# A change to a kernel

A Trainium2 kernel in Tile. Each change is traced through the code before it is run; then its result is given, and at the end why.

## The inputs

From the reference program:

~~~python
D_MODEL = 1024
BATCH = 1
SEQ = 512
DEPTH = 2
N_MIXERS = 4
EPS = 1e-6
Q_BLOCK = 128
D_FF = 4 * D_MODEL
DSA_HEADS = 8
DSA_HEAD_DIM = D_MODEL // DSA_HEADS
IDX_HEADS = 8
IDX_DIM = 64
TOPK_MAX = 256
DSA_IN = 3 * D_MODEL + IDX_HEADS * IDX_DIM + IDX_DIM + IDX_HEADS
CONV_WIDTH = 31
MLA_HEADS = 16
MLA_Q_LORA = 384
MLA_KV_LORA = 256
MLA_NOPE = 64
MLA_ROPE = 32
MLA_V = 64
ROPE_THETA = 10000.0
MLA_IN = MLA_Q_LORA + MLA_KV_LORA + MLA_ROPE
GDN_HEADS = 8
GDN_DK = 128
GDN_DV = 128
GDN_CONV = 4
GDN_CHUNK = 64
GDN_HK = GDN_HEADS * GDN_DK
GDN_HV = GDN_HEADS * GDN_DV
GDN_IN = 2 * GDN_HK + 2 * GDN_HV + 2 * GDN_HEADS
_first_inputs = first_inputs
_narrow_inputs = first_inputs
N_EVEN = (DEPTH + 1) // 2
N_ODD = DEPTH // 2
NORM_EPS = 1e-6
RG_WIDTH = D_MODEL
RG_HEADS = 8
RG_HEAD_DIM = RG_WIDTH // RG_HEADS
RG_CONV = 4
RG_C = 8.0
RG_CONV_LEFT = 2
SC_WIDTH = D_MODEL
SC_CONV = 3
SC_CONV_LEFT = 1
EVEN_IN = 2 * RG_WIDTH + 4 * SC_WIDTH
EVEN_MIX = RG_WIDTH + SC_WIDTH
def setup_inputs(seed=0):
    out = dict(first_inputs(seed))
    for name, value in second_inputs(seed + 1).items():
        if name != "x":
            out[name + "_2"] = value
    return out
def setup_inputs(seed=0):
    import zlib
    import numpy as np
    out = dict(_drawn_inputs(seed))
    spreads = {}
    factors = {'even_norm_post_2': 2.693,
     'rg_conv_b_2': 8.0,
     'rg_gate_b_2': 8.0,
     'odd_norm_post_2': 3.616,
     'gla_norm_g_2': 3.165}
    for name, (base, spread) in spreads.items():
        noise = np.random.default_rng([zlib.crc32(name.encode()), seed]).standard_normal(out[name].shape)
        drawn = base * np.exp(spread * noise) if base else spread * noise
        out[name] = __import__('jax').numpy.asarray(drawn.astype(out[name].dtype))
    for name, factor in factors.items():
        out[name] = (out[name] * factor).astype(out[name].dtype)
    return out
~~~

## The kernel

This version passes the check below. Parts that the changes do not touch are left out, as marked.

~~~python
from contextlib import ExitStack
import concourse.bass as bass
import concourse.tile as tile
from concourse import mybir
from concourse._compat import with_exitstack
F32 = mybir.dt.float32
F32R = mybir.dt.float32r
U32 = mybir.dt.uint32
AF = mybir.ActivationFunctionType
ALU = mybir.AluOpType
PSUM = bass.MemoryType.PSUM
P = 128
NT = 512
KD = 8
# ... lines 15 to 38 left out
def tile_model(ctx, tc, xT, wall, gwall, vecs, wglr, wdw, dft, out, taps=None):
# ... lines 40 to 44 left out
    const = ctx.enter_context(tc.tile_pool(name="const", bufs=1))
    stage = ctx.enter_context(tc.tile_pool(name="stage", bufs=1))
    ring = ctx.enter_context(tc.tile_pool(name="ring", bufs=1))
    big = ctx.enter_context(tc.tile_pool(name="big", bufs=1))
    ps = ctx.enter_context(tc.tile_pool(name="ps", bufs=1, space=PSUM))
    R = 3
    PAIRS = 2
    RGH, XAB, DCH, HDH, TKH = 0.7, 6, 1.0, 2.0, 1.5
    def psum(tag, name):
        n = {"mm": 3, "a": 2, "b": 2, "c": 1}[tag]
        return ps.tile([P, NT], F32, tag=tag, name=name, bufs=n)
    st = {"split": 0, "dma": 0, "lo": dve, "own": None, "credit": 0.0, "rot": 0}
# ... lines 57 to 60 left out
            t = stage.tile([P, 2048], F32, tag="stg", name="stg", bufs=PAIRS)
# ... lines 62 to 68 left out
    def split_to(i):
        while st["split"] <= min(i, 2 * NPAIR - 1):
# ... lines 71 to 77 left out
            eng = st["lo"]
# ... lines 79 to 89 left out
    bg = []
    def step(n=1.0):
        if n == "all":
            for g in list(bg):
                try:
                    next(g)
                except StopIteration:
                    bg.remove(g)
            return
        st["credit"] += n
        while st["credit"] >= 1.0 and bg:
            st["credit"] -= 1.0
            g = bg.pop(0)
            try:
                next(g)
                bg.insert(st["rot"] if len(bg) >= st["rot"] else len(bg), g)
            except StopIteration:
                st["credit"] += 1.0
        if not bg:
            st["credit"] = 0.0
    def drain():
        while bg:
            step()
    def mac(o, hi, lo, k, w, xh, xl, first, last, ns=slice(0, NT)):
        pe.matmul(o, lhsT=hi[:, w], rhs=xh[:, k, ns], start=first, stop=False)
        pe.matmul(o, lhsT=hi[:, w], rhs=xl[:, k, ns], start=False, stop=False)
        pe.matmul(o, lhsT=lo[:, w], rhs=xh[:, k, ns], start=False, stop=last)
    def chunk(o, xh, xl, hook=0, wt=None, ks=range(KD)):
        hi, lo = wt or weights()
        for k in ks:
            mac(o, hi, lo, k, slice(k * P, (k + 1) * P), xh, xl, k == 0, k == KD - 1)
            if k % 2 and hook:
# ... lines 122 to 136 stand in the diff
            else:
                last.append((k, hi, lo))
        for n in range(8):
            for k, hi, lo in last:
                mac(outs[n], hi, lo, k, slice(n * P, (n + 1) * P), xh, xl, False, k == KD - 1)
    vec = const.tile([P, NVEC], F32, name="vec")
    nc.sync.dma_start(vec, vecs)
    def V(name, i=0, n=1):
        o = VEC[name] + i
        return vec[:, o:o + n]
    warm = const.tile([P, 1], F32, name="warm")
    dve.memset(warm, 0.0)
    act.activation(warm, warm, AF.Copy)
    h = big.tile([P, KD, NT], F32, name="h")
    XH = big.tile([P, KD, NT], F32R, name="XH")
    XL = big.tile([P, KD, NT], F32R, name="XL")
# ... lines 153 to 157 left out
    ident = const.tile([P, P], F32, name="ident")
    dve.memset(ident, 1.0)
    pool.affine_select(ident, ident, pattern=[[-1, P]], compare_op=ALU.is_equal, fill=0.0, base=0, channel_multiplier=1)
    onesc = const.tile([P, 1], F32, name="onesc")
# ... lines 162 to 165 left out
    rs = const.tile([P, NT], F32, name="rs")
    rs2 = const.tile([P, NT], F32, name="rs2")
    sacc = const.tile([P, NT], F32, name="sacc")
    sacc2 = const.tile([P, NT], F32, name="sacc2")
    tmp_pool = [None]
    def tmp(name="t"):
        return tmp_pool[0].tile([P, NT], F32, tag="t", name=name, bufs=tmp_pool[1])
# ... lines 173 to 175 left out
    def add_sq(k, src, acc, scale=1.0):
        if k == 0:
            act.activation(acc, src, AF.Square, scale=scale)
        else:
            t = tmp("sq")
            act.activation(t, src, AF.Square, scale=scale)
            pool.tensor_tensor(out=acc, in0=acc, in1=t, op=ALU.add)
    def prime(func):
        act.activation(warm, warm, func)
    def means(m, acc, col, scale_col):
        for j in range(4):
            for a, src in enumerate(acc):
                pe.matmul(m[:, col + j:col + j + 1], lhsT=src[:, j * P:(j + 1) * P], rhs=scale_col, start=a == 0, stop=a == len(acc) - 1)
    def spread(dst, cols):
        b = psum("c", "spread")
        for j in range(4):
            pe.matmul(b[:, j * P:(j + 1) * P], lhsT=cols[:, j:j + 1].to_broadcast([P, P]), rhs=ident, start=True, stop=True)
        act.activation(dst, b, AF.Copy)
    def small(name):
        return const.tile([P, 4], F32, tag="small", name=name, bufs=6)
    def rsqrt_cols(dst, src):
        s = small("sd")
        n = src.shape[-1]
# ... lines 199 to 211 stand in the diff
    def split(dh, dl, src):
        act.activation(dh, src, AF.Copy)
        dve.tensor_tensor(out=dl, in0=src, in1=dh, op=ALU.subtract)
    def tap(name, src):
        if name in taps:
            nc.sync.dma_start(taps[name], src)
    with ExitStack() as d1:
        dp = d1.enter_context(tc.tile_pool(name="dsa", bufs=1))
        tmp_pool[:] = [dp, 5]
        kT = dp.tile([P, 8, NT], F32, name="kT")
        vS = dp.tile([P, 4, 1024], F32, name="vS")
# ... lines 223 to 230 left out
        for k in range(KD):
            operand(k, V("gmix", k))
            if k == 1:
                split_to(0)
        for k in range(KD):
            add_sq(k, h[:, k, :], sacc)
# ... lines 237 to 243 left out
        first = [psum("mm", "kiwi")]
        chunk(first[0], XH, XL)
        for m in range(4):
            first.append(psum("mm" if m < 2 else "a", "qi"))
# ... lines 248 to 254 stand in the diff
        def prep():
            yield
            act.activation(rT, rc, AF.Copy)
            pt = psum("a", "wiT")
            for j in range(4):
                pe.transpose(pt[:, j * P:(j + 1) * P], kw[:, j * P:(j + 1) * P], ident)
            act.activation(wiT, pt.rearrange("p (j c) -> p j c", j=4)[:, :, 64:72], AF.Copy, scale=8 ** -0.5 * 64 ** -0.5)
# ... lines 262 to 265 left out
            d = tmp("kid")
            dve.tensor_tensor(out=d[0:64], in0=kw[0:64], in1=mu[0:64], op=ALU.subtract)
            sq = tmp("kisq")
# ... lines 269 to 273 left out
            sd = tmp("kisd")
            act.activation(sd[0:64], va[0:64], AF.Sqrt, bias=eps[0:64])
            ri = tmp("kiri")
# ... lines 277 to 309 left out
        bg.extend(index(j) for j in range(1, 4))
# ... lines 311 to 314 left out
        for g in range(2):
            acc = [psum("mm", "v0"), psum("mm", "v1"), psum("a", "v2"), psum("a", "v3")]
# ... lines 317 to 330 left out
        drain()
# ... lines 332 to 337 left out
        def attend():
            units = [(hd, j) for hd in range(8) for j in range(4)]
            live = {}
            onow = {}
            def logits(u):
                hd, j = u
# ... lines 344 to 354 left out
                ri = ap.tile([P, 1], F32, tag="ri", name="ri", bufs=4)
# ... lines 356 to 359 left out
            def transp(u):
                hd, j = u
# ... lines 362 to 368 left out
            def pv(u):
                hd, j = u
# ... lines 371 to 391 left out
        for m in range(8):
# ... lines 393 to 395 left out
            dve.tensor_tensor(out=q, in0=o, in1=rs, op=ALU.mult)
            qh[m] = q
            if m == 0:
                bg.append(attend())
        part = []
        for i in range(3):
            o = psum("mm", "wo")
            wt = weights(2 - i)
            chunk(o, OH, OL, hook=2, wt=wt, ks=range(KD - 2))
            part.append((o, wt))
        for o, wt in part:
            chunk(o, OH, OL, hook=0, wt=wt, ks=range(KD - 2, KD - 1))
        drain()
        for m in range(8):
            if m < 3:
                o, wt = part[m]
                chunk(o, OH, OL, wt=wt, ks=range(KD - 1, KD))
                split_to(cur[0] + m)
            else:
                o = psum("mm", "wo")
                chunk(o, OH, OL)
# ... lines 417 to 423 stand in the diff
            UH = mp.tile([P, KD, NT], F32R, name="UH")
            UL = mp.tile([P, KD, NT], F32R, name="UL")
            acc = mp.tile([P, KD, NT], F32, name="acc")
            for g in range(4):
                for m in range(8):
# ... lines 429 to 435 stand in the diff
                    u = tmp("u")
                    dve.tensor_tensor(out=u, in0=r, in1=r, op=ALU.mult)
                    act.activation(UH[:, m, :], u, AF.Copy)
                    pool.tensor_tensor(out=UL[:, m, :], in0=u, in1=UH[:, m, :], op=ALU.subtract)
                for m in range(8):
                    o = psum("mm", "w2")
                    chunk(o, UH, UL)
                    a = acc[:, m, :]
                    if g == 0:
                        act.activation(a, o, AF.Copy)
                    elif g < 3:
                        dve.tensor_tensor(out=a, in0=o, in1=a, op=ALU.add)
                    else:
                        t = tmp("y")
# ... lines 450 to 457 stand in the diff
        tmp_pool[:] = [cp, 6]
        YH = cp.tile([P, KD, NT], F32R, name="YH")
        YL = cp.tile([P, KD, NT], F32R, name="YL")
# ... lines 461 to 469 left out
        sS = cp.tile([P, NT], F32, name="sS")
        E1 = cp.tile([P, NT], F32, name="E1")
        dsum = cp.tile([P, NT], F32, name="dsum")
        ones512 = cp.tile([P, P], F32, name="ones512")
        pool.memset(ones512, 1.0 / 512)
        def wfreq():
            for _ in range(5):
                yield
            for i in range(2):
                for c in range(2):
                    o = psum("b", "wf")
                    pe.matmul(o[0:NF], lhsT=fw[i], rhs=wn[:, c * 512:(c + 1) * 512], start=True, stop=True)
                    act.activation(Wf[i][:, c * 512:(c + 1) * 512], o[0:NF], AF.Copy)
                    yield
        def centre(m, last=False):
            ym = y[:, m, :]
            dve.tensor_tensor(out=ym, in0=ym, in1=sS, op=ALU.subtract)
            eng = dve if last else pool
            if m == 0:
                act.activation(dsum, ym, AF.Copy)
                act.activation(sacc, ym, AF.Square)
            else:
                eng.tensor_tensor(out=dsum, in0=dsum, in1=ym, op=ALU.add)
                t = tmp("sq")
                act.activation(t, ym, AF.Square)
                eng.tensor_tensor(out=sacc, in0=sacc, in1=t, op=ALU.add)
        def conv(m, u):
            yield
            t = psum("b", "uT")
            for b in range(4):
                pe.transpose(t[:, b * P:(b + 1) * P], u[:, b * P:(b + 1) * P], ident)
            uT = cp.tile([P, NT], F32, tag="uT", name="uT", bufs=1)
            act.activation(uT, t, AF.Copy)
# ... lines 503 to 523 left out
            for b in range(4):
                bb = slice(b * P, (b + 1) * P)
                pe.matmul(o[:, bb], lhsT=pr[0, 0][:, bb], rhs=inv[0], start=True, stop=False)
                pe.matmul(o[:, bb], lhsT=pr[0, 1][:, bb], rhs=inv[1], start=False, stop=True)
            act.activation(y[:, m, :], o, AF.Identity, bias=V("bdw", m))
            yield
            if m < 4:
                if m == 1:
                    pool.tensor_tensor(out=sS, in0=y[:, 0, :], in1=y[:, 1, :], op=ALU.add)
                elif m > 1:
                    pool.tensor_tensor(out=sS, in0=sS, in1=y[:, m, :], op=ALU.add)
                if m == 3:
# ... lines 536 to 539 left out
                    act.activation(sS, c, AF.Copy)
                    for q in range(4):
                        centre(q)
                        yield
            else:
# ... lines 545 to 568 stand in the diff
        means(c1, [dsum], 0, onesc)
        means(c1, [sacc], 4, onesc)
        e1, v = small("e1"), small("v")
        act.activation(e1, c1[:, 0:4], AF.Copy)
        dve.tensor_tensor(out=v, in0=e1, in1=e1, op=ALU.mult)
        dve.tensor_tensor(out=v, in0=c1[:, 4:8], in1=v, op=ALU.subtract)
        rsqrt_cols(rc, v)
        prime(AF.Sigmoid)
        dve.tensor_tensor(out=e1, in0=e1, in1=rc, op=ALU.mult)
# ... lines 578 to 594 stand in the diff
        for m in range(8):
            add_sq(m, h[:, m, :], sacc)
    tap("h3", h)
    gfe = const.tile([P, 8], F32, name="gfe")
    dve.tensor_tensor(out=gfe, in0=V("gfin", 0, 8), in1=V("epre", 0, 8), op=ALU.mult)
    def after_last(m):
# ... lines 601 to 607 stand in the diff
        tmp_pool[:] = [ep, 6]
        sz = ep.tile([P, KD, NT], F32, name="sz")
        yb = ep.tile([P, KD, NT], F32, name="yb")
# ... lines 611 to 614 left out
        gp = e2.enter_context(tc.tile_pool(name="rg", bufs=1))
        def softplus_neg():
            lam = V("rlam", 0, 16)
            al = gp.tile([P, 16], F32, name="al")
            act.activation(al, lam, AF.Abs)
            ex = gp.tile([P, 16], F32, name="ex")
            act.activation(ex, al, AF.Exp, scale=-1.0)
            de = gp.tile([P, 16], F32, name="de")
            dve.tensor_scalar(de, ex, 2.0, None, op0=ALU.add)
            dve.reciprocal(de, de)
            s = gp.tile([P, 16], F32, name="s1")
            dve.tensor_tensor(out=s, in0=ex, in1=de, op=ALU.mult)
            s2 = gp.tile([P, 16], F32, name="s2")
            dve.tensor_tensor(out=s2, in0=s, in1=s, op=ALU.mult)
            pl = gp.tile([P, 16], F32, name="pl")
            dve.memset(pl, 1.0 / 19)
            for n in (17, 15, 13, 11, 9, 7, 5, 3, 1):
                dve.tensor_tensor(out=pl, in0=pl, in1=s2, op=ALU.mult)
                dve.tensor_scalar(pl, pl, 1.0 / n, None, op0=ALU.add)
            dve.tensor_tensor(out=pl, in0=pl, in1=s, op=ALU.mult)
            mn = gp.tile([P, 16], F32, name="mn")
            dve.tensor_scalar(mn, lam, -1.0, 0.0, op0=ALU.mult, op1=ALU.max)
# ... lines 637 to 643 stand in the diff
            rsqrt_cols(rc, m[:, 0:4])
            t, r2 = small("t"), small("r2")
            dve.tensor_tensor(out=t, in0=rc, in1=rc, op=ALU.mult)
# ... lines 647 to 653 stand in the diff
        def gate_split():
            t = gw.pop("st")
            wh = gp.tile([P, 1024], F32R, tag="gwh", name="gwh", bufs=1)
            wl = gp.tile([P, 1024], F32R, tag="gwl", name="gwl", bufs=1)
            act.activation(wh, t, AF.Copy)
            pool.tensor_tensor(out=wl, in0=t, in1=wh, op=ALU.subtract)
            gw["w"] = (wh, wl)
        def gate_load(g):
            t = gp.tile([P, 1024], F32, tag="gst", name="gst", bufs=1)
            nc.sync.dma_start(t, gwall[g])
            gw["st"] = t
        def rg(m):
            while m not in xas:
                yield
            xa = xas.pop(m)
            u = gp.tile([P, NT], F32, tag="ua", name="ua", bufs=2)
            w0 = VEC["rcw"] + m * 4
            dve.tensor_scalar(u, xa[:, 0:NT], vec[:, w0:w0 + 1], V("rcb", m), op0=ALU.mult, op1=ALU.add)
            for k in range(1, 4):
                dve.scalar_tensor_tensor(u, xa[:, k:k + NT], vec[:, w0 + k:w0 + k + 1], u, op0=ALU.mult, op1=ALU.add)
            yield
# ... lines 675 to 680 stand in the diff
            wh, wl = gw["w"]
            for d in range(2):
                for g in range(2):
                    q = (m % 2) * 4 + d * 2 + g
                    w = slice(q * P, (q + 1) * P)
# ... lines 686 to 689 left out
                    s = gp.tile([P, NT], F32, tag="ri", name="ri", bufs=5)
                    act.activation(s, o, AF.Sigmoid, bias=V("rgb", m * 4 + d * 2 + g))
# ... lines 692 to 697 left out
            while m not in zas:
                yield
            sg = tmp("sg")
            act.activation(sg, sz[:, m, :], AF.Sigmoid)
            pool.tensor_tensor(out=sz[:, m, :], in0=sz[:, m, :], in1=sg, op=ALU.mult)
            th, aa, hs = [], [], []
# ... lines 704 to 709 left out
            for d in range(2):
                a = gp.tile([P, NT], F32, tag="aa", name="aa", bufs=2)
                act.activation(a, si[d, 0], AF.Exp, scale=ncx[:, 2 * m + d:2 * m + d + 1])
                act.activation(si[d, 0], a, AF.Square)
                dve.scalar_tensor_tensor(th[d], si[d, 0], 1.0, th[d], op0=ALU.add, op1=ALU.mult)
                aa.append(a)
            yield
            for d in range(2):
                act.activation(th[d], th[d], AF.Sqrt)
                dve.tensor_tensor(out=th[d], in0=si[d, 1], in1=th[d], op=ALU.mult)
                hh = gp.tile([P, NT], F32, tag="hh", name="hh", bufs=2)
                if d == 0:
                    dve.tensor_tensor_scan(hh, aa[d], th[d], 0.0, op0=ALU.mult, op1=ALU.add)
                else:
                    dve.tensor_tensor_scan(hh[:, ::-1], aa[d][:, ::-1], th[d][:, ::-1], 0.0, op0=ALU.mult, op1=ALU.add)
                hs.append(hh)
                yield
            pool.tensor_tensor(out=hs[0], in0=hs[0], in1=hs[1], op=ALU.add)
            pool.tensor_tensor(out=sz[:, m, :], in0=sz[:, m, :], in1=hs[0], op=ALU.mult)
            yield
        gate_load(0)
# ... lines 731 to 746 stand in the diff
            pool.memset(xa[:, 0:2], 0.0)
            pool.memset(xa[:, NT + 2:], 0.0)
            dve.tensor_tensor(out=xa[:, 2:NT + 2], in0=o, in1=rs2, op=ALU.mult)
            xas[m] = xa
            bg.append(rg(m))
        def do_za(m):
            o = psum("mm", "za")
            chunk(o, XH, XL, hook=RGH)
            dve.tensor_tensor(out=sz[:, m, :], in0=o, in1=rs2, op=ALU.mult)
            zas.add(m)
        for kind, m in XZ:
            (do_xa if kind == "x" else do_za)(m)
        for m in range(8):
            o = psum("mm", "gc")
            chunk(o, XH, XL, hook=RGH)
            gcs = tmp("gc")
            act.activation(gcs, o, AF.Copy)
            o = psum("mm", "xb")
            chunk(o, XH, XL, hook=RGH)
            pr = tmp("gx")
# ... lines 767 to 784 left out
            sg = tmp("sg")
            act.activation(sg, z, AF.Sigmoid)
            dve.tensor_tensor(out=cv, in0=cv, in1=z, op=ALU.mult)
            dve.tensor_tensor(out=cv, in0=cv, in1=sg, op=ALU.mult)
            dve.scalar_tensor_tensor(h[:, m, :], h[:, m, :], V("gfin", m), rs, op0=ALU.mult, op1=ALU.mult)
        drain()
# ... lines 791 to 796 left out
        for k in range(KD):
            split(XH[:, k, :], XL[:, k, :], yb[:, k, :])
        acc = yb
        for m in range(8):
            o = psum("mm", "wob")
            chunk(o, XH, XL)
            act.activation(acc[:, m, :], o, AF.Copy)
            split(BH[:, m, :], BL[:, m, :], sz[:, m, :])
        for m in range(8):
            o = psum("mm", "woa")
# ... lines 807 to 820 stand in the diff
        tmp_pool[:] = [op, 6]
        e2 = ExitStack()
        gp = e2.enter_context(tc.tile_pool(name="gla", bufs=1))
# ... lines 824 to 835 stand in the diff
        Sm = []
        for d in range(2):
            mf = gp.tile([P, P], F32, name=f"mf{d}")
# ... lines 839 to 841 left out
            mk.append(mf.bitcast(U32)[:, None, :].to_broadcast([P, 4, P]))
            t = gp.tile([P, 4, P], F32, name=f"Sm{d}")
            pool.memset(t, 0.0)
# ... lines 845 to 861 stand in the diff
        qs = 128 ** -0.5
        def decay(hd):
            la, ex, C = {}, {}, {}
            for d in range(2):
                z = psum("b", "z")
                r0 = 32 * d
                pe.matmul(z, lhsT=wgl[r0:r0 + 16, hd * P:(hd + 1) * P], rhs=lrT[r0:r0 + 16, :], start=True, stop=True)
                b = V("bgl", d * 4 + hd)
                az = tmp("az")
                act.activation(az, z, AF.Abs, bias=b)
                act.activation(az, az, AF.Exp, scale=-1.0)
                t = tmp("la")
                dve.tensor_scalar(t, z, b, 0.0, op0=ALU.add, op1=ALU.min)
                la[d], ex[d] = t, az
                yield
            for d in range(2):
# ... lines 878 to 880 left out
                if d == 0:
                    dve.tensor_tensor_scan(c, rst, la[d], 0.0, op0=ALU.mult, op1=ALU.add)
                else:
                    dve.tensor_tensor_scan(c[:, ::-1], rst, la[d][:, ::-1], 0.0, op0=ALU.mult, op1=ALU.add)
# ... lines 885 to 888 left out
                gm = gp.tile([P, 4], F32, name=f"gm{hd}{d}")
                dve.tensor_tensor(out=gm, in0=tot[:, :, 0], in1=mid[:, :, 0], op=ALU.subtract)
                if d == 0:
                    dve.tensor_tensor(out=gm[:, 0:3], in0=gm[:, 0:3], in1=mid[:, 1:4, 0], op=ALU.add)
                else:
                    dve.tensor_tensor(out=gm[:, 1:4], in0=gm[:, 1:4], in1=mid[:, 0:3, 0], op=ALU.add)
                gam[hd, d] = gm
                M = la[d]
                dve.tensor_tensor(out=M.rearrange("p (a b) -> p a b", a=4), in0=C4, in1=mid.to_broadcast([P, 4, P]), op=ALU.subtract)
            for d in (1, 0):
                dst = qkb if d else qk
                act.activation(gam[hd, d], gam[hd, d], AF.Exp, scale=GA)
                act.activation(ex[d], la[d], AF.Exp, scale=GA)
                act.activation(la[d], la[d], AF.Exp, scale=-GA)
                dve.scalar_tensor_tensor(dst[:, hd, :], qk[:, hd, :], qs, ex[d], op0=ALU.mult, op1=ALU.mult)
                pool.tensor_tensor(out=dst[:, 4 + hd, :], in0=qk[:, 4 + hd, :], in1=la[d], op=ALU.mult)
                E[hd, d] = (dst[:, hd, :], dst[:, 4 + hd, :])
                yield
        def head(hd):
            U = {}
            for d in range(2):
                qt, kt = E[hd, d]
                s = psum("b", "gsc")
                for p in range(4):
                    pp = slice(p * P, (p + 1) * P)
# ... lines 914 to 920 stand in the diff
                order = range(3) if d == 0 else range(3, 0, -1)
                for p in order:
                    pp = slice(p * P, (p + 1) * P)
                    pe.transpose(t[:, pp], kt[:, pp], ident)
                kT_ = gp.tile([P, NT], F32, tag="kTs", name="kTs", bufs=2)
                sl = slice(0, 3 * P) if d == 0 else slice(P, 4 * P)
                act.activation(kT_[:, sl], t[:, sl], AF.Copy)
                yield
                Z = None
                gm = gam[hd, d]
                for p in order:
                    kp = psum("b", "kv")
                    pe.matmul(kp[:, :256], lhsT=kT_[:, p * P:(p + 1) * P], rhs=vS[:, p, hd * 256:(hd + 1) * 256], start=True, stop=True)
                    zt = gp.tile([P, 256], F32, tag="Z", name="Z", bufs=4)
                    if Z is None:
                        dve.tensor_copy(zt, kp[:, :256])
                    else:
                        pprev = p - 1 if d == 0 else p + 1
                        dve.scalar_tensor_tensor(zt, Z, gm[:, pprev:pprev + 1], kp[:, :256], op0=ALU.mult, op1=ALU.add)
                    Z = zt
                    ut = gp.tile([P, 256], F32, tag="U", name="U", bufs=12)
# ... lines 942 to 947 stand in the diff
                o = psum("a", "go")
                ec = slice(hd * 256 + eh * P, hd * 256 + (eh + 1) * P)
                eu = slice(eh * P, (eh + 1) * P)
                for p in range(4):
                    pp = slice(p * P, (p + 1) * P)
                    pe.matmul(o[:, pp], lhsT=vS[:, p, ec], rhs=Sc[:, p, :], start=True, stop=False)
                    if p > 0:
                        pe.matmul(o[:, pp], lhsT=U[0, p][:, eu], rhs=E[hd, 0][0][:, pp], start=False, stop=p == 3)
                    if p < 3:
                        pe.matmul(o[:, pp], lhsT=U[1, p][:, eu], rhs=E[hd, 1][0][:, pp], start=False, stop=True)
                t = tmp("osq")
                act.activation(t, o, AF.Square)
                sq.append(t)
                os_.append(o)
                yield
            m = psum("c", "om")
            means(m, sq, 0, ones256)
            rh = small("rh")
            rsqrt_cols(rh, m[:, 0:4])
            yield
            ri = tmp("ori")
            spread(ri, rh)
            yield
            for eh in range(2):
                on = tmp("on")
                dve.scalar_tensor_tensor(on, os_[eh], V("glg", eh), ri, op0=ALU.mult, op1=ALU.mult)
                m = 2 * hd + eh
                while m not in sr:
                    yield
                pool.tensor_tensor(out=sr[m], in0=on, in1=sr[m], op=ALU.mult)
# ... lines 978 to 986 stand in the diff
                for kk in range(2):
                    k = 2 * c + kk
                    wh = hi[:, kk * 512:(kk + 1) * 512]
                    wl = lo[:, kk * 512:(kk + 1) * 512]
                    for t in range(4):
                        xs = slice(t * P, (t + 1) * P)
# ... lines 993 to 1003 stand in the diff
            z = tmp("rz")
            dve.tensor_tensor(out=z, in0=o, in1=rs, op=ALU.mult)
            sg = gp.tile([P, NT], F32, tag="sr", name="sr", bufs=8)
            act.activation(sg, z, AF.Sigmoid)
            pool.tensor_tensor(out=sg, in0=z, in1=sg, op=ALU.mult)
            sr[m] = sg
        def tosplit():
            for m in range(8):
                while m not in done:
                    yield
                split(XH[:, m, :], XL[:, m, :], sr[m])
        ts = tosplit()
        while bg:
            step()
            next(ts, None)
        for _ in ts:
            pass
        e2.close()
        yp = e.enter_context(tc.tile_pool(name="yout", bufs=1))
        st["own"] = (yp, 8)
# ... lines 1024 to 1029 stand in the diff
                if half == 0:
                    wts.append(weights())
                hi, lo = wts[m]
# ... lines 1033 to 1059 stand in the diff
    f = np.arange(NF)
    ang = lambda j: 2.0 * np.pi * ((np.asarray(j)[:, None] * f[None, :]) % n) / n
    t = np.zeros((P, NDFT), np.float64)
    own = ang(np.arange(P) + TAPS - 1)
    t[:, 0:NF], t[:, NF:2 * NF] = np.cos(own), -np.sin(own)
    before = ang(np.arange(TAPS - 1))
# ... lines 1066 to 1071 left out
def _layout(a):
# ... lines 1073 to 1075 left out
    def cols(w, c0, c1):
        for c in range(c0, c1, P):
            chunks.append(w[:, c:c + P].reshape(KD, P, P).transpose(1, 0, 2).reshape(P, 1024))
# ... lines 1079 to 1082 left out
    def mlp(i):
        w1, w2 = f("mlp_w1")[i], f("mlp_w2")[i]
        for g in range(4):
            cols(w1, g * 1024, (g + 1) * 1024)
            cols(w2[g * 1024:(g + 1) * 1024], 0, 1024)
# ... lines 1088 to 1115 left out
    lr = w[:, 3072:3104]
# ... lines 1117 to 1177 left out
~~~

## The check

Each version is built for the chip and then run in the instruction-level simulator with its race detector on. The run must end, and the outputs must be finite and agree with the reference within bounds. A version can fail by a data race, a semaphore race, a deadlock, NaN or inf, wrong values, a read of memory that it has not written, or a refusal by the build. The simulator fills memory that was never written with NaN and refuses most reads of bytes that still belong to an earlier tile. Tile gives a tile its slot at its first write; tiles of one tag take their slots in the order in which the code first writes them, while other ready work may be reordered; a deadlock over slots is found when the kernel is built.

## Change 1, to the kernel above

~~~diff
--- before.py
+++ after.py
@@ -122,15 +122,22 @@
                 step(hook)
     def banks8():
         return [psum(t, "ko") for t in ("mm", "mm", "mm", "a", "a", "b", "b", "c")]
-    def kouter(outs, xh, xl, each=None):
-        if each:
-            each(0)
-            each(1)
+    def kouter(outs, xh, xl, each=()):
+        n_st = len(each)
+        def feed(i):
+            for s in reversed(range(n_st)):
+                m = i - s
+                if 0 <= m < KD:
+                    each[s](m)
+        fed = 0
+        for i in range(n_st + 1):
+            feed(fed)
+            fed += 1
         last = []
         for k in range(KD):
             hi, lo = weights()
-            if each and k + 2 < KD:
-                each(k + 2)
+            feed(fed)
+            fed += 1
             if k < KD - 2:
                 for n in range(8):
                     mac(outs[n], hi, lo, k, slice(n * P, (n + 1) * P), xh, xl, k == 0, False)
@@ -199,13 +206,10 @@
         act.activation(s[:, :n], src, AF.Sqrt, bias=eps)
         dve.reciprocal(dst, s[:, :n])
     rc = const.tile([P, 4], F32, name="rc")
-    def finish_rstd(acc, dst, between=None):
+    def stats(acc):
         m = psum("c", "mean")
         means(m, [acc], 0, onesc)
         rsqrt_cols(rc, m[:, 0:4])
-        if between:
-            between()
-        spread(dst, rc)
     def new_h(k, g):
         operand(k, g)
         add_sq(k, h[:, k, :], sacc)
@@ -248,7 +252,9 @@
             chunk(first[-1], XH, XL)
             if m == 1:
                 st["lo"] = pool
-                finish_rstd(sacc, rs)
+                stats(sacc)
+            if m == 2:
+                spread(rs, rc)
         dve.tensor_tensor(out=kw, in0=first[0], in1=rs, op=ALU.mult)
         for m in range(4):
             dve.tensor_tensor(out=qi[:, m, :], in0=first[1 + m], in1=rs, op=ALU.mult)
@@ -417,7 +423,7 @@
             dve.tensor_tensor(out=h[:, m, :], in0=o, in1=h[:, m, :], op=ALU.add)
             new_h(m, V("gmlp", m))
     tap("h1", h)
-    def mlp(nextg, after):
+    def mlp(after):
         with ExitStack() as e:
             mp = e.enter_context(tc.tile_pool(name="mlp", bufs=1))
             tmp_pool[:] = [mp, 8]
@@ -429,7 +435,9 @@
                     o = psum("mm", "w1")
                     chunk(o, XH, XL)
                     if g == 0 and m == 4:
-                        finish_rstd(sacc, rs)
+                        stats(sacc)
+                    if g == 0 and m == 5:
+                        spread(rs, rc)
                         dve.tensor_tensor(out=rs2, in0=rs, in1=rs, op=ALU.mult)
                     r = tmp("relu")
                     act.activation(r, o, AF.Relu)
@@ -450,8 +458,10 @@
                         dve.tensor_tensor(out=t, in0=o, in1=a, op=ALU.add)
                         dve.tensor_tensor(out=t, in0=t, in1=rs2, op=ALU.mult)
                         dve.tensor_tensor(out=h[:, m, :], in0=h[:, m, :], in1=t, op=ALU.add)
-                        after(m)
-    mlp(None, lambda m: new_h(m, V("gmix", 8 + m)))
+                        if m:
+                            after(m - 1)
+            after(7)
+    mlp(lambda m: new_h(m, V("gmix", 8 + m)))
     tap("h2", h)
     with ExitStack() as e:
         cp = e.enter_context(tc.tile_pool(name="conv", bufs=1))
@@ -545,24 +555,35 @@
                 centre(m, m == 7)
             yield
         bg.append(wfreq())
-        for m in range(8):
-            o = psum("mm", "a2")
-            chunk(o, XH, XL, hook="all")
-            if m == 0:
-                finish_rstd(sacc, rs)
+        wait = []
+        def gate_half(m, o):
             t2 = tmp("t2")
             dve.tensor_tensor(out=t2, in0=o, in1=rs, op=ALU.mult)
             sg = tmp("sg")
             act.activation(sg, t2, AF.Sigmoid, bias=V("bpw1", 8 + m))
             if m == 7:
                 prime(AF.Sqrt)
-            o = psum("mm", "a1")
-            chunk(o, XH, XL, hook="all")
+            sgs[m] = sg
+        def lin_half(m, o):
             t1 = tmp("t1")
             dve.tensor_tensor(out=t1, in0=o, in1=rs, op=ALU.mult)
             u = cp.tile([P, NT], F32, tag="u", name="u", bufs=2)
-            dve.scalar_tensor_tensor(u, t1, V("bpw1", m), sg, op0=ALU.add, op1=ALU.mult)
+            dve.scalar_tensor_tensor(u, t1, V("bpw1", m), sgs.pop(m), op0=ALU.add, op1=ALU.mult)
             bg.append(conv(m, u))
+        sgs = {}
+        for c in range(16):
+            m = c // 2
+            o = psum("mm", "a1" if c % 2 else "a2")
+            chunk(o, XH, XL, hook="all" if c > 2 else 0)
+            if c == 1:
+                stats(sacc)
+            if c == 2:
+                spread(rs, rc)
+            wait.append((lin_half if c % 2 else gate_half, m, o))
+            if c >= 2:
+                while wait:
+                    f, mm, oo = wait.pop(0)
+                    f(mm, oo)
         while bg:
             step("all")
         c1 = psum("b", "lnm")
@@ -578,17 +599,23 @@
         spread(rs, rc)
         spread(E1, e1)
         outs = banks8()
-        def lnorm(m):
+        zz = {}
+        def ln_a(m):
             ym = y[:, m, :]
             dve.tensor_tensor(out=ym, in0=ym, in1=rs, op=ALU.mult)
             dve.tensor_tensor(out=ym, in0=ym, in1=E1, op=ALU.subtract)
+        def ln_b(m):
+            ym = y[:, m, :]
             z = tmp("z")
             sg = tmp("sg")
             act.activation(sg, ym, AF.Sigmoid, scale=V("lng", m), bias=V("lnb", m))
             act.activation(z, ym, AF.Identity, scale=V("lng", m), bias=V("lnb", m))
+            zz[m] = (z, sg)
+        def ln_c(m):
+            z, sg = zz.pop(m)
             dve.tensor_tensor(out=z, in0=z, in1=sg, op=ALU.mult)
             split(YH[:, m, :], YL[:, m, :], z)
-        kouter(outs, YH, YL, each=lnorm)
+        kouter(outs, YH, YL, [ln_a, ln_b, ln_c])
         for m in range(8):
             dve.scalar_tensor_tensor(h[:, m, :], outs[m], V("bpw2", m), h[:, m, :], op0=ALU.add, op1=ALU.add)
             operand(m, V("gmlp", 8 + m))
@@ -601,7 +628,7 @@
         operand(m, gfe[:, m:m + 1])
         add_sq(m, h[:, m, :], sacc)
         add_sq(m, h[:, m, :], sacc2, scale=V("gfin", m))
-    mlp(None, after_last)
+    mlp(after_last)
     tap("h4", h)
     with ExitStack() as e:
         ep = e.enter_context(tc.tile_pool(name="even", bufs=1))
@@ -637,7 +664,7 @@
             dve.scalar_tensor_tensor(cx, pl, 2.0, mn, op0=ALU.mult, op1=ALU.add)
             dve.tensor_scalar(cx, cx, 8.0, None, op0=ALU.mult)
             dve.tensor_scalar(ncx, cx, -1.0, None, op0=ALU.mult)
-        def comb_scale():
+        def comb_a():
             m = psum("c", "mean")
             means(m, [sacc], 0, onesc)
             means(m, [sacc2], 4, onesc)
@@ -647,7 +674,10 @@
             dve.tensor_tensor(out=t, in0=m[:, 4:8], in1=t, op=ALU.mult)
             rsqrt_cols(r2, t)
             dve.tensor_tensor(out=r2, in0=r2, in1=rc, op=ALU.mult)
-            spread(rs2, r2)
+            comb["r2"] = r2
+        comb = {}
+        def comb_b():
+            spread(rs2, comb["r2"])
             spread(rs, rc)
             pool.tensor_tensor(out=rq, in0=rs2, in1=rs2, op=ALU.mult)
         xas, zas, gw = {}, set(), {}
@@ -675,6 +705,7 @@
             uh = gp.tile([P, NT], F32R, tag="uah", name="uah", bufs=2)
             ul = gp.tile([P, NT], F32R, tag="ual", name="ual", bufs=2)
             split(uh, ul, u)
+            yield
             yield
             yield
             si = {}
@@ -731,16 +762,18 @@
         def do_xa(m):
             o = psum("mm", "xa")
             chunk(o, XH, XL, hook=RGH)
+            xaw.append((m, o))
             if m == 0:
-                xaw.append(o)
-                return
-            if m == 1:
-                comb_scale()
                 softplus_neg()
-                put_xa(0, xaw[0])
                 gate_split()
                 gate_load(1)
-            put_xa(m, o)
+            if m == 1:
+                comb_a()
+            if m >= 2:
+                if m == 2:
+                    comb_b()
+                while xaw:
+                    put_xa(*xaw.pop(0))
         xaw = []
         def put_xa(m, o):
             xa = gp.tile([P, NT + 3], F32, tag="xa", name="xa", bufs=XAB)
@@ -807,14 +840,18 @@
             chunk(o, BH, BL)
             dve.tensor_tensor(out=acc[:, m, :], in0=o, in1=acc[:, m, :], op=ALU.add)
             add_sq(m, acc[:, m, :], sacc)
-        finish_rstd(sacc, rs)
+            if m == 6:
+                prime(AF.Sqrt)
+        stats(sacc)
+        spread(rs, rc)
         def next_x(m):
             t = tmp("yn")
             dve.scalar_tensor_tensor(t, acc[:, m, :], V("epost", m), rs, op0=ALU.mult, op1=ALU.mult)
             dve.tensor_tensor(out=h[:, m, :], in0=h[:, m, :], in1=t, op=ALU.add)
+        def next_op(m):
             new_h(m, V("opre", m))
         oqk = banks8()
-        kouter(oqk, XH, XL, each=next_x)
+        kouter(oqk, XH, XL, [next_x, next_op])
     tap("h5", h)
     with ExitStack() as e:
         op = e.enter_context(tc.tile_pool(name="odd", bufs=1))
@@ -824,12 +861,12 @@
         vS = gp.tile([P, 4, 1024], F32, name="vS2")
         qk = gp.tile([P, 8, NT], F32, name="qk")
         qkb = gp.tile([P, 8, NT], F32, name="qkb")
-        lrT = gp.tile([P, NT], F32, name="lrT")
+        lrT = sacc2
         rT = gp.tile([P, 4], F32, name="rT2")
         wgl = gp.tile([48, NT], F32, name="wgl")
         nc.sync.dma_start(wgl[0:16], wglr[0])
         nc.sync.dma_start(wgl[32:48], wglr[1])
-        rst = gp.tile([P, NT], F32, name="rst")
+        rst = rs2
         pool.memset(rst, 1.0)
         pool.memset(rst.rearrange("p (a b) -> p a b", a=4)[:, :, 0:1], 0.0)
         mk = []
@@ -845,17 +882,22 @@
             Sm.append(t)
         ones256 = gp.tile([P, 1], F32, name="ones256")
         pool.memset(ones256, 1.0 / 256)
-        for m in (0, 1, 7):
-            act.activation(qk[:, m, :], oqk[m], AF.Copy)
-        o = psum("mm", "lr")
-        chunk(o, XH, XL)
-        finish_rstd(sacc, rs)
+        for m in range(8):
+            if m % 2:
+                dve.tensor_copy(qk[:, m, :], oqk[m])
+            else:
+                act.activation(qk[:, m, :], oqk[m], AF.Copy)
+        lro = psum("mm", "lr")
+        chunk(lro, XH, XL)
+        stats(sacc)
         act.activation(rT, rc, AF.Copy)
-        dve.tensor_tensor(out=lrT, in0=o, in1=rs, op=ALU.mult)
-        for m in range(2, 7):
-            dve.tensor_tensor(out=qk[:, m, :], in0=oqk[m], in1=rs, op=ALU.mult)
-        for m in (0, 1, 7):
-            pool.tensor_tensor(out=qk[:, m, :], in0=qk[:, m, :], in1=rs, op=ALU.mult)
+        def scale_qk():
+            spread(rs, rc)
+            dve.tensor_tensor(out=lrT, in0=lro, in1=rs, op=ALU.mult)
+            for m in (0, 4, 1, 5, 2, 6, 3, 7):
+                pool.tensor_tensor(out=qk[:, m, :], in0=qk[:, m, :], in1=rs, op=ALU.mult)
+            yield
+            yield
         GA = 1.0 / 16
         E = {}
         gam = {}
@@ -914,7 +956,7 @@
                     pe.matmul(s[:, pp], lhsT=kt[:, pp], rhs=qt[:, pp], start=True, stop=True)
                 dve.copy_predicated(Sm[d], mk[d], s.rearrange("p (a b) -> p a b", a=4))
                 if d == 1:
-                    Sc = gp.tile([P, 4, P], F32, tag="Sc", name="Sc", bufs=1)
+                    Sc = gp.tile([P, 4, P], F32, tag="Sc", name="Sc", bufs=2)
                     pool.tensor_tensor(out=Sc, in0=Sm[0], in1=Sm[1], op=ALU.add)
                 yield
                 t = psum("b", "ktT")
@@ -942,6 +984,8 @@
                     act.activation(ut, zt, AF.Copy, scale=gm[:, p:p + 1])
                     U[d, p + 1 if d == 0 else p - 1] = ut
                     yield
+            while not vdone:
+                yield
             os_ = []
             sq = []
             for eh in range(2):
@@ -978,9 +1022,17 @@
                 done.append(m)
                 yield
         done = []
+        vdone = []
         sr = {}
+        bg.append(scale_qk())
         bg.extend(decay(i) for i in range(4))
         for g in range(2):
+            if g == 1:
+                while len(bg) > 2:
+                    step()
+                bg.insert(0, head(0))
+                bg.insert(2, head(1))
+                st["rot"] = 2
             acc = [psum("mm", "v0"), psum("mm", "v1"), psum("a", "v2"), psum("a", "v3")]
             for c in range(4):
                 hi, lo = weights()
@@ -993,11 +1045,12 @@
                         pe.matmul(acc[t], lhsT=XH[:, k, xs], rhs=wh, start=k == 0, stop=False)
                         pe.matmul(acc[t], lhsT=XH[:, k, xs], rhs=wl, start=False, stop=False)
                         pe.matmul(acc[t], lhsT=XL[:, k, xs], rhs=wh, start=False, stop=k == KD - 1)
-                    step(DCH)
+                    step(DCH if g == 0 else 2 * DCH)
             for t in range(4):
                 act.activation(vS[:, t, g * 512:(g + 1) * 512], acc[t], AF.Copy, scale=rT[:, t:t + 1])
-        drain()
-        bg.extend(head(hd) for hd in range(4))
+        vdone.append(1)
+        bg.extend([head(2), head(3)])
+        st["rot"] = 1
         for m in range(8):
             o = psum("mm", "r")
             chunk(o, XH, XL, hook=HDH)
@@ -1024,6 +1077,24 @@
         acc = yp.tile([P, KD, NT], F32, name="yacc")
         wts = []
         HN = NT // 2
+        def tail_a(half):
+            mt = psum("c", "mean")
+            for j in range(2):
+                t0 = half * HN + j * P
+                pe.matmul(mt[:, j:j + 1], lhsT=sacc[:, t0:t0 + P], rhs=onesc, start=True, stop=True)
+            rsqrt_cols(rc[:, 2 * half:2 * half + 2], mt[:, 0:2])
+        def tail_b(half):
+            hs = slice(half * HN, (half + 1) * HN)
+            b = psum("c", "spread")
+            for j in range(2):
+                pe.matmul(b[:, j * P:(j + 1) * P], lhsT=rc[:, 2 * half + j:2 * half + j + 1].to_broadcast([P, P]), rhs=ident, start=True, stop=True)
+            act.activation(rs[:, hs], b[:, :HN], AF.Copy)
+            for m in range(8):
+                eng = pool if m in (2, 5) else dve
+                eng.tensor_tensor(out=acc[:, m, hs], in0=acc[:, m, hs], in1=rs[:, hs], op=ALU.mult)
+                eng.tensor_tensor(out=h[:, m, hs], in0=h[:, m, hs], in1=acc[:, m, hs], op=ALU.add)
+                if m % 2:
+                    nc.sync.dma_start(out[:, m - 1:m + 1, hs], h[:, m - 1:m + 1, hs])
         for half in range(2):
             hs = slice(half * HN, (half + 1) * HN)
             for m in range(8):
@@ -1033,27 +1104,19 @@
                 o = psum("mm", "wod")
                 for k in range(KD):
                     mac(o[:, :HN], hi, lo, k, slice(k * P, (k + 1) * P), XH, XL, k == 0, k == KD - 1, hs)
-                act.activation(acc[:, m, hs], o[:, :HN], AF.Copy, scale=V("opost", m))
+                if half and m == 2:
+                    tail_a(0)
+                if half and m == 3:
+                    tail_b(0)
                 if m == 0:
                     act.activation(sacc[:, hs], o[:, :HN], AF.Square)
                 else:
                     t = tmp("sq")
                     act.activation(t[:, :HN], o[:, :HN], AF.Square)
-                    pool.tensor_tensor(out=sacc[:, hs], in0=sacc[:, hs], in1=t[:, :HN], op=ALU.add)
-            mt = psum("c", "mean")
-            for j in range(2):
-                pe.matmul(mt[:, j:j + 1], lhsT=sacc[:, half * HN + j * P:half * HN + (j + 1) * P], rhs=onesc, start=True, stop=True)
-            rsqrt_cols(rc[:, 0:2], mt[:, 0:2])
-            b = psum("c", "spread")
-            for j in range(2):
-                pe.matmul(b[:, j * P:(j + 1) * P], lhsT=rc[:, j:j + 1].to_broadcast([P, P]), rhs=ident, start=True, stop=True)
-            act.activation(rs[:, hs], b[:, :HN], AF.Copy)
-            for m in range(8):
-                eng = pool if m in (3, 6) else dve
-                eng.tensor_tensor(out=acc[:, m, hs], in0=acc[:, m, hs], in1=rs[:, hs], op=ALU.mult)
-                eng.tensor_tensor(out=h[:, m, hs], in0=h[:, m, hs], in1=acc[:, m, hs], op=ALU.add)
-                if m % 2:
-                    nc.sync.dma_start(out[:, m - 1:m + 1, hs], h[:, m - 1:m + 1, hs])
+                    (dve if m == 7 else pool).tensor_tensor(out=sacc[:, hs], in0=sacc[:, hs], in1=t[:, :HN], op=ALU.add)
+                act.activation(acc[:, m, hs], o[:, :HN], AF.Copy, scale=V("opost", m))
+        tail_a(1)
+        tail_b(1)
 def _dft():
     import numpy as np
     n = 2 * (NF - 1)
~~~

### Trace

1. Hunks in order.
- `kouter`: `each` becomes a list of staged callables, fed with a skew.
- `finish_rstd` becomes `stats` (PSUM tag "c", `rc`), with `spread` called apart.
- First projection: stats at m=1, spread at m=2.
- `mlp`: stats at m=4, spread at m=5; `after` lags by one.
- Conv gates: 16 chunks, a `wait` list, `hook` 0 for c≤2.
- Layer norm: `ln_a/b/c`, dict `zz`, tmp tag "t".
- `comb_scale` split in two; `rg` gains a yield; `do_xa` queues up to three "mm" banks.
- Even tail: prime, stats, spread; `next_x` and `next_op`.
- Odd: `lrT = sacc2`, `rst = rs2`; evacuation of the eight `oqk` banks; `scale_qk` generator; `Sc` bufs 2; `vdone`; heads 0 and 1 start inside g=1; `rot` 2, then 1.
- Output tail: `tail_a`, `tail_b`, `rc` columns 2·half, `acc` written after the square.

2. `kouter`, n_st=3. The prelude feeds i=0..3: a0; b0,a1; c0,b1,a2; c1,b2,a3. At k=0 `feed(4)` gives c2,b3,a4. At k=5 `feed(9)` gives c7. Block k is complete before its matmuls. With n_st=2, the prelude feeds 0..2 and k=0 feeds 3; x7 comes at i=7 and op7 at i=8, k=5. Block 7 is used last, so coverage holds. `zz` keeps (z, sg) for at most two blocks, four of the six "t" slots, plus a new pair after c frees one. This closes.

3. First projection: `kiwi`, m=0 and m=1 hold three "mm"; m=2,3 hold two "a". `mean` and `spread` use the single "c" bank in turn, and `rs` is first read after the loop. In `mlp`, `rs2` is written at g=0, m=5 and read at g=3. `after(m-1)` for m=1..7 and `after(7)` cover 0..7.

4. Conv: c=0,1,2 take the three "mm" banks, and at c=2 the list empties as gate0, lin0, gate1. `spread` precedes it, so `rs` is ready. c=3 asks for "mm" after the c=0 bank has its reader, so slots close.
Is `Wf` written before `conv(0)` reads it? `wfreq` needs nexts 1..5 for plain yields, and writes at nexts 6 to 9. Earlier, c=0 and c=1 gave it 8 nexts before `conv(0)` was appended. Now c≤2 has hook 0, so `wfreq` has had none when `conv(0)` joins at c=2. From c=3 both advance one per `step("all")`. `Wf[1][:, 0:512]` is written at next 8. The lines of `conv` that read `Wf` and their yields are left out (503 to 523). If the read comes before next 8, it reads unwritten bytes. This stays open as a possible fault.

5. `do_xa`: m=0,1,2 hold three "mm" banks; at m=2 `comb_b` uses "c" and `put_xa` empties all three, provided no "za" comes among them. `XZ` is left out. `comb["r2"]` is a "small" tile with six slots; between `comb_a` and `comb_b` nothing printed allocates "small". `gw["st"]` comes from `gate_load(0)` before m=0.

6. Odd aliases: `lrT = sacc2` reuses a tile last read by `means(m,[sacc2],...)`, which is earlier in code. `rst = rs2` is overwritten after the even block's readers; dependencies order both. `oqk` banks are all evacuated before "lr" takes an "mm". `lro` holds one "mm" while g=0 takes v0 and v1, making three. `scale_qk` is first in `bg` and reads it at its first next. `decay` starts after it only if it is not overtaken; its body issues all its work on that first next, so this closes.

7. Early heads and `vS`. `head(0)` and `head(1)` read `vS[:, p, hd * 256:(hd + 1) * 256]`, columns 0..511, all written at the end of g=0. The whole-row reads in the "go" part cover the same 256-column range. `E[0,*]` and `E[1,*]` exist because `while len(bg) > 2` finishes scale_qk, decay0 and decay1 under front insertion. Is `rot` 0 there? The initial value is 0 and some lines are left out. In the passing code four fresh heads were queued; with `rot` 1 they would run in lockstep and meet the pattern of step 9, so 0 is consistent with it.

8. Scheduling of g=1. Ending decay1 refunds a credit, so D2 gets one next. List: [H0, D2, H1, D3], `rot` 2. Popping H0 and inserting at 2 cycles H0, D2, H1. `step(2 * DCH)` runs 8 times: 16 nexts. `decay` prints four yields, so D2 has three left: H0,D2,H1 three times (9), H0 (10), D2 ends with refund, leaving [H1, H0, D3]. Then H1, H0, D3, H1, H0, D3 complete 16. H0 has had 6 nexts, H1 5, and the list is [H1, H0, D3].
With a hidden fifth yield: four rounds (12), H0 (13), D2 ends, H1, H0, D3 (16): again 6, 5 and [H1, H0, D3]. With a sixth: five rounds and H0 make 16, list [D2, H1, H0, D3]; D2 then ends at once, giving the same state.

9. After `vdone.append(1)`, `rot` is 1 and H2, H3 are appended. H1 is popped and inserted at index 1, then H0, so the two alternate and D3 waits. `head` has per d: one yield after `copy_predicated`, one after `kT_`, three in `for p in order`; 10 in all. The first `o = psum("a", "go")` is therefore at next 11, the second at next 12. Order: H1=6, H0=7, H1=7, H0=8, and so on to H1=10, H0=11, H1=11, H0=12. The "a" requests are H0.go0, H1.go0, H0.go1, H1.go1.

10. Does "a" have room? `{"mm": 3, "a": 2, "b": 2, "c": 1}` gives two slots. v2 and v3 free theirs after the g=1 `act.activation(vS...)`. H0.go0 and H1.go0 then take both. `os_.append(o)` keeps each bank until `dve.scalar_tensor_tensor(on, os_[eh], ...)`. That read needs `ri`, from `rh`, from `means(m, sq, 0, ones256)`, whose second `sq` is the Square of the head's own go1. So H0.go0 frees only after H0.go1 is written, and H0.go1 needs a slot. H1.go0 frees only after H1.go1, which comes later on the same tag. First writes of a tag follow code order, so reordering other ready work cannot help. Eight PSUM banks in all (the Trainium skill, PSUM page) are taken by 3+2+2+1, so no spare exists. The cycle is closed.

11. Remaining: U has 12 slots, six per head for two heads, which fits. `Sm[d]` is shared, but each `copy_predicated` and `Sc` add are ordered by tile tracking; in d=0 of one head and d=1 of another, the interleave could mix `Sm[0]`: H0 fills `Sm[0]` at next 1 and reads it at next 6, while H1 fills `Sm[0]` at its next 1, before that. H0's `Sc` would then add H1's scores: a wrong value, a second consequence of running heads together. Output tail: `rc[:, 0:2]` and `rc[:, 2:4]` are written before their spreads; `tail_b(0)` precedes the half=1, m=3 writes and touches only columns 0..255, already complete.

12. Ranking. The "a" slot cycle depends only on code order and is found when the kernel is built. The mixed `Sm[0]` would show only in a run. The early `Wf` read rests on left-out lines. The forecast is a deadlock over the PSUM tag "a" between heads 0 and 1.

Verdict before the run: it deadlocks (chance of passing: 6 in 100).

### Result

The version deadlocked.

~~~text
DeadlockException: Deadlock detected!
Tile go_11893 (needed by I-11894, InstMatmult from kernel.py::997) is waiting for a slot of tag 'a' of pool 'ps' (bufs=2); all of that tag's slots are held by go_11861, go_11880.
Tile stg_12091 (needed by I-12092, InstDMACopy from kernel.py::66) is waiting for a slot of tag 'stg' (without tag= or offset=, a tile's tag is its name) of pool 'stage' (bufs=2); all of that tag's slots are held by stg_11759, stg_11970.
If the tiles on a line above must be live at the same time, raise bufs= for their tag or give some of them another tag.
  line 1236, in kernel: with _tile.TileContext(nc) as tc:
~~~

## Trying a fix

Steps 9 and 10 found it: go_11893 fits H0.go1, with go_11861 and go_11880 as H0.go0 and H1.go0; the stg line likely follows. Ending `rot` at 0 serialises only the two-bank phase. The mixed `Sm[0]` of step 11 needs a per-head `Sc` from d=0.

~~~diff
--- before.py
+++ after.py
@@ -956,7 +956,9 @@
                     pe.matmul(s[:, pp], lhsT=kt[:, pp], rhs=qt[:, pp], start=True, stop=True)
                 dve.copy_predicated(Sm[d], mk[d], s.rearrange("p (a b) -> p a b", a=4))
-                if d == 1:
+                if d == 0:
                     Sc = gp.tile([P, 4, P], F32, tag="Sc", name="Sc", bufs=2)
-                    pool.tensor_tensor(out=Sc, in0=Sm[0], in1=Sm[1], op=ALU.add)
+                    dve.tensor_copy(Sc, Sm[0])
+                else:
+                    pool.tensor_tensor(out=Sc, in0=Sc, in1=Sm[1], op=ALU.add)
                 yield
                 t = psum("b", "ktT")
@@ -1051,5 +1053,5 @@
         vdone.append(1)
         bg.extend([head(2), head(3)])
-        st["rot"] = 1
+        st["rot"] = 0
         for m in range(8):
             o = psum("mm", "r")
~~~

With `rot` 0, head 1 finishes before head 0 goes on, so one head at a time asks for the two "a" banks. The early overlap in g=1 stays. Two `Sc` slots hold heads 0 and 1; heads 2 and 3 come after both, and no space is added. The main risk is a fault that the build deadlock hid: the `Wf` order of step 4, or the left-out `XZ` order of step 5. Either could still fail the run. Chance of passing: 66 in 100.

The patched version read memory that it had not written, or went out of bounds.

~~~text
RuntimeError: Attempt to read data for sbuf tensor Wf0_4612 (id: 694) accessed memory that's potentially conflicting with
  - y_4587 (line 179, id: 686)
~~~

### A second try, on top of the first

The build now passes, so the deadlock is gone and a hidden fault shows, the one that step 4 left open. `Wf0` is read before its first write: its bytes still belong to y_4587, made at line 179, likely the `mlp` tile `tmp("y")`. `wfreq` yields five times and writes on nexts 6 to 9. Formerly chunks c=0 and c=1, with four steps each, gave it eight nexts before `conv(0)` was queued. The change's `hook="all" if c > 2 else 0` gives it none, so from c=3 both advance together and `conv(0)` likely multiplies by round 4 or 5. Stepping in c=0 to 2 gives twelve rounds, enough for all four writes before `conv(0)` joins. Cutting the five yields would rest on the left-out yields of `conv`.

~~~diff
--- before.py
+++ after.py
@@ -575,5 +575,5 @@
             m = c // 2
             o = psum("mm", "a1" if c % 2 else "a2")
-            chunk(o, XH, XL, hook="all" if c > 2 else 0)
+            chunk(o, XH, XL, hook="all")
             if c == 1:
                 stats(sacc)
~~~

During c=0 to 2 `bg` holds only `wfreq` among printed generators, since `conv(0)` is appended after the c=2 chunk. All four `Wf` writes then precede every `conv` in the code. `wfreq` uses tag "b", while the three waiting outputs hold "mm" and `stats` and `spread` use "c", so no slot cycle arises. Remaining risks are later faults that this read hid, such as the left-out `XZ` order or a wrong value in the odd block. Chance of passing: 78 in 100.

The patched version passed the check.

The pass bears out the `Wf` cause; both faults are cured for the check (not run on a chip). It does not test the `Sc` hunk alone. The first try's "serialises only the two-bank phase" is false: `rot` 0 runs the rest of head 1 and of head 0, then the whole of `decay(3)` and of heads 2 and 3, each in turn, more order than the two banks need. The alternation of heads after `vdone.append(1)` and the `hook` of 0 are given up.

## Why change 1 failed

The rule, from code and message: tiles that must live together have to fit `bufs`, and a generator that keeps one across a yield must still be able to reach its releasing read. Before the change `drain()`, then four heads with `rot` 0 (inferred in step 7, since lines are left out), let one head run at a time.

The second fault's rule is that Tile orders a read only after writes that stand earlier in the code. Generator steps decide that order. Before the change the eight steps of the first two chunks issued three of the four `Wf` writes, and the fourth came at next 9, still ahead of the first next of `conv(0)`.

On a chip. The build stops while the instructions are being ordered, so no program exists and nothing reaches a chip.

The trace in hindsight. The forecast of a deadlock was right. Steps 9 and 10 decided it: 5 + 5 = 10 yields in each head before its first "go", "go" at nexts 11 and 12, and three requests on two slots. Step 2 counts high, without harm: each `feed` runs `ln_c(m)` before `ln_b(m + 1)`, so `zz` holds one pair at a time.

Step 4 left the early `Wf` read open; the run after the first try showed it to be real, though the lines of `conv` that read `Wf` stay left out. Step 5 leaves `XZ` unseen, step 7 infers `rot` 0, and step 8 rests on the hidden yields of `decay`. Step 11's second fault, `Sm[0]` overwritten by head 1 before head 0 sums it, follows from the code. No run showed it, and the patched version removes it with a copy into each head's `Sc`.

To carry over. When generators that ran one after another are made to alternate, count for each shared tag the tiles each one holds across its yields, and check that one generator can still reach its releasing read. Check also buffers such as `Sm` that are written before a yield and read after it. When steps are taken away, recount which generator's writes still come before another's reads.
